# Sample-row accumulator copy: from a fourth transpose and per-block copies to one on-chip DMA, with the readers of that slab re-ordered

A Trainium2 kernel in raw Bass, reviewed for correctness before it was run.

## The reference

~~~python
import jax, jax.numpy as jnp
from jax import lax
import numpy as np
D_MODEL = 2048
BATCH = 1
SEQ = 256
DEPTH = 1
DEC_BATCH = 8
DEC_SEQ = 1
PAST_LEN = 2048
PAGE_SIZE = 128
N_MEM = 256
CHUNK = 128
GMLP_GROUPS = 6
GMLP_GROUP_DIM = 128
GMLP_WIDTH = GMLP_GROUPS * GMLP_GROUP_DIM
POOL_WINDOWS = (2, 4, 8, 16)
POOL_GROUPS = len(POOL_WINDOWS)
POOL_GROUP_DIM = 192
POOL_WIDTH = POOL_GROUPS * POOL_GROUP_DIM
POOL_STATE = max(POOL_WINDOWS) - 1
XA_HEADS = 4
XA_HEAD_DIM = 128
XA_WIDTH = XA_HEADS * XA_HEAD_DIM
N_BRANCHES = 3
IN_WIDTH = 2 * GMLP_WIDTH + POOL_WIDTH + XA_WIDTH + N_BRANCHES * D_MODEL
SPLITS = (GMLP_WIDTH, 2 * GMLP_WIDTH, 2 * GMLP_WIDTH + POOL_WIDTH,
          2 * GMLP_WIDTH + POOL_WIDTH + XA_WIDTH)
N_EXPERT_GROUPS = 4
EXPERTS_PER_GROUP = 8
N_EXPERTS = N_EXPERT_GROUPS * EXPERTS_PER_GROUP
TOP_K = 2
D_EXPERT = 512
EPS = 1e-6
kernel_name = "hybrid_gmlp_pool_memxattn_hmoe_step"
def rmsnorm(x, g):
    xf = x.astype(jnp.float32)
    y = xf * lax.rsqrt(jnp.mean(xf * xf, axis=-1, keepdims=True) + EPS)
    return (y * g.astype(jnp.float32)).astype(x.dtype)
def layernorm(x, g, b):
    xf = x.astype(jnp.float32)
    mu = jnp.mean(xf, axis=-1, keepdims=True)
    xc = xf - mu
    var = jnp.mean(xc * xc, axis=-1, keepdims=True)
    return (xc * lax.rsqrt(var + EPS) * g.astype(jnp.float32) + b.astype(jnp.float32)).astype(x.dtype)
def chunk_spatial_gate(u, v, w_s, b_s):
    bsz, L, _ = v.shape
    n_chunks = -(-L // CHUNK)
    pad = n_chunks * CHUNK - L
    vp = jnp.pad(v, ((0, 0), (0, pad), (0, 0))).reshape(bsz, n_chunks, CHUNK, GMLP_GROUPS, GMLP_GROUP_DIM)
    mask = jnp.tril(jnp.ones((CHUNK, CHUNK), dtype=bool))
    w = jnp.where(mask, w_s, 0).astype(v.dtype)
    mixed = jnp.einsum('gij,bcjgh->bcigh', w, vp) + b_s.T.astype(v.dtype)[None, None, :, :, None]
    mixed = mixed.reshape(bsz, n_chunks * CHUNK, GMLP_WIDTH)[:, :L]
    return u * mixed
def multi_scale_pool(p_ext, n_prefix, w_pool, pool_scale):
    T = p_ext.shape[1]
    pf = p_ext.astype(jnp.float32)
    cs = jnp.concatenate([jnp.zeros_like(pf[:, :1]), jnp.cumsum(pf, axis=1)], axis=1)
    t = jnp.arange(T)
    outs = []
    for g, w in enumerate(POOL_WINDOWS):
        lo_c, hi_c = g * POOL_GROUP_DIM, (g + 1) * POOL_GROUP_DIM
        hi = cs[:, 1:, lo_c:hi_c]
        lo = jnp.pad(cs[:, :T + 1 - w, lo_c:hi_c], ((0, 0), (w - 1, 0), (0, 0)))
        cnt = jnp.minimum(t + 1, w).astype(jnp.float32)[None, :, None]
        diff = ((hi - lo) / cnt - pf[:, :, lo_c:hi_c])[:, n_prefix:].astype(p_ext.dtype)
        outs.append(jnp.einsum('blc,cd->bld', diff, w_pool[g]))
    return jnp.concatenate(outs, axis=-1) * pool_scale
def memory_kv(mem, g_mem, w_mkv):
    bsz, m, _ = mem.shape
    kv = rmsnorm(mem, g_mem) @ w_mkv
    k, v = jnp.split(kv, 2, axis=-1)
    return (k.reshape(bsz, m, XA_HEADS, XA_HEAD_DIM), v.reshape(bsz, m, XA_HEADS, XA_HEAD_DIM))
def memory_attention(q, k, v):
    bsz, L = q.shape[0], q.shape[1]
    s = jnp.einsum('blhd,bmhd->bhlm', q * (XA_HEAD_DIM ** -0.5), k.astype(q.dtype)).astype(jnp.float32)
    p = jax.nn.softmax(s, axis=-1).astype(q.dtype)
    o = jnp.einsum('bhlm,bmhd->blhd', p, v.astype(q.dtype))
    return o.reshape(bsz, L, XA_WIDTH)
def mixer_block(x, mem_k, mem_v, pool_prefix, g_mix, w_in, ln_v_g, ln_v_b, w_s, b_s,
                w_pool, pool_scale, w_br_a, w_br_b, w_br_c, w_o):
    bsz, L, _ = x.shape
    xn = rmsnorm(x, g_mix)
    z = xn @ w_in
    u_pre, v_pre, p_in, q, gate_pre = jnp.split(z, SPLITS, axis=-1)
    u = jax.nn.gelu(u_pre, approximate=False)
    v = layernorm(jax.nn.gelu(v_pre, approximate=False), ln_v_g, ln_v_b)
    br_a = chunk_spatial_gate(u, v, w_s, b_s)
    if pool_prefix is None:
        n_prefix, p_ext = 0, p_in
    else:
        n_prefix = pool_prefix.shape[1]
        p_ext = jnp.concatenate([pool_prefix.astype(p_in.dtype), p_in], axis=1)
    br_b = multi_scale_pool(p_ext, n_prefix, w_pool, pool_scale)
    br_c = memory_attention(q.reshape(bsz, L, XA_HEADS, XA_HEAD_DIM), mem_k, mem_v)
    gates = jax.nn.sigmoid(gate_pre.astype(jnp.float32)).astype(x.dtype).reshape(bsz, L, N_BRANCHES, D_MODEL)
    merged = (gates[:, :, 0] * (br_a @ w_br_a) + gates[:, :, 1] * (br_b @ w_br_b)
              + gates[:, :, 2] * (br_c @ w_br_c))
    return x + merged @ w_o, v, p_ext[:, -POOL_STATE:]
def hierarchical_moe(x, g_ffn, w_rg, b_rg, w_re, b_re, w_gate, w_up, w_down):
    bsz, L, _ = x.shape
    xn = rmsnorm(x, g_ffn).reshape(bsz * L, D_MODEL)
    g_logits = (xn @ w_rg).astype(jnp.float32) + b_rg.astype(jnp.float32)
    g_probs = jax.nn.softmax(g_logits, axis=-1)
    grp = jnp.argmax(g_logits, axis=-1)
    p_grp = jnp.take_along_axis(g_probs, grp[:, None], axis=-1)
    e_logits = jnp.einsum('nd,gde->nge', xn, w_re).astype(jnp.float32) + b_re.astype(jnp.float32)
    e_sel = jnp.take_along_axis(e_logits, grp[:, None, None], axis=1)[:, 0]
    top_v, top_i = lax.top_k(e_sel, TOP_K)
    top_w = jax.nn.softmax(top_v, axis=-1) * p_grp
    flat_idx = grp[:, None] * EXPERTS_PER_GROUP + top_i
    combine = jnp.sum(jax.nn.one_hot(flat_idx, N_EXPERTS, dtype=jnp.float32) * top_w[..., None], axis=1)
    combine = combine.reshape(-1, N_EXPERT_GROUPS, EXPERTS_PER_GROUP).astype(x.dtype)
    out = jnp.zeros_like(xn)
    for g in range(N_EXPERT_GROUPS):
        h = jax.nn.silu(jnp.einsum('nd,edf->nef', xn, w_gate[g])) * jnp.einsum('nd,edf->nef', xn, w_up[g])
        out = out + jnp.einsum('nef,efd->nd', h * combine[:, g, :, None], w_down[g])
    return x + out.reshape(bsz, L, D_MODEL)
def setup_inputs(seed: int = 0) -> dict:
    key = jax.random.key(seed)
    ks = iter(jax.random.split(key, 48))
    f32 = jnp.float32
    def nrm(shape, scale):
        return jax.random.normal(next(ks), shape, f32) * scale
    def gain(shape):
        return 1.0 + 0.05 * jax.random.normal(next(ks), shape, f32)
    G, E = N_EXPERT_GROUPS, EXPERTS_PER_GROUP
    return {
        "x_prompt": nrm((BATCH, SEQ, D_MODEL), 1.0),
        "x_sample": nrm((DEC_BATCH, DEC_SEQ, D_MODEL), 1.0),
        "mem_prompt": nrm((BATCH, N_MEM, D_MODEL), 1.0),
        "cache_mem_k": nrm((DEPTH, DEC_BATCH, N_MEM, XA_HEADS, XA_HEAD_DIM), 1.0),
        "cache_mem_v": nrm((DEPTH, DEC_BATCH, N_MEM, XA_HEADS, XA_HEAD_DIM), 1.0),
        "state_pool": nrm((DEPTH, DEC_BATCH, POOL_STATE, POOL_WIDTH), 1.0),
        "g_mix": gain((DEPTH, D_MODEL)),
        "w_in": nrm((DEPTH, D_MODEL, IN_WIDTH), D_MODEL ** -0.5),
        "ln_v_g": gain((DEPTH, GMLP_WIDTH)),
        "ln_v_b": nrm((DEPTH, GMLP_WIDTH), 0.02),
        "w_s": nrm((DEPTH, GMLP_GROUPS, CHUNK, CHUNK), CHUNK ** -0.5),
        "b_s": gain((DEPTH, GMLP_GROUPS, CHUNK)),
        "w_pool": nrm((DEPTH, POOL_GROUPS, POOL_GROUP_DIM, POOL_GROUP_DIM), POOL_GROUP_DIM ** -0.5),
        "pool_scale": gain((DEPTH, POOL_WIDTH)),
        "g_mem": gain((DEPTH, D_MODEL)),
        "w_mkv": nrm((DEPTH, D_MODEL, 2 * XA_WIDTH), D_MODEL ** -0.5),
        "w_br_a": nrm((DEPTH, GMLP_WIDTH, D_MODEL), GMLP_WIDTH ** -0.5),
        "w_br_b": nrm((DEPTH, POOL_WIDTH, D_MODEL), POOL_WIDTH ** -0.5),
        "w_br_c": nrm((DEPTH, XA_WIDTH, D_MODEL), XA_WIDTH ** -0.5),
        "w_o": nrm((DEPTH, D_MODEL, D_MODEL), D_MODEL ** -0.5),
        "g_ffn": gain((DEPTH, D_MODEL)),
        "w_rg": nrm((DEPTH, D_MODEL, G), D_MODEL ** -0.5),
        "b_rg": nrm((DEPTH, G), 0.01),
        "w_re": nrm((DEPTH, G, D_MODEL, E), D_MODEL ** -0.5),
        "b_re": nrm((DEPTH, G, E), 0.01),
        "w_gate": nrm((DEPTH, G, E, D_MODEL, D_EXPERT), D_MODEL ** -0.5),
        "w_up": nrm((DEPTH, G, E, D_MODEL, D_EXPERT), D_MODEL ** -0.5),
        "w_down": nrm((DEPTH, G, E, D_EXPERT, D_MODEL), D_EXPERT ** -0.5),
        "g_final": gain((D_MODEL,)),
    }
def reference(x_prompt, x_sample, mem_prompt, cache_mem_k, cache_mem_v, state_pool,
              g_mix, w_in, ln_v_g, ln_v_b, w_s, b_s, w_pool, pool_scale, g_mem, w_mkv,
              w_br_a, w_br_b, w_br_c, w_o, g_ffn, w_rg, b_rg, w_re, b_re,
              w_gate, w_up, w_down, g_final):
    h_p, h_s = x_prompt, x_sample
    mk_p, mv_p, ps_p, ps_s, gv_s = [], [], [], [], []
    for l in range(DEPTH):
        mix_w = (g_mix[l], w_in[l], ln_v_g[l], ln_v_b[l], w_s[l], b_s[l], w_pool[l], pool_scale[l],
                 w_br_a[l], w_br_b[l], w_br_c[l], w_o[l])
        ffn_w = (g_ffn[l], w_rg[l], b_rg[l], w_re[l], b_re[l], w_gate[l], w_up[l], w_down[l])
        k_p, v_p = memory_kv(mem_prompt, g_mem[l], w_mkv[l])
        h_p, _, pool_p = mixer_block(h_p, k_p, v_p, None, *mix_w)
        h_p = hierarchical_moe(h_p, *ffn_w)
        h_s, v_s, pool_s = mixer_block(h_s, cache_mem_k[l], cache_mem_v[l], state_pool[l], *mix_w)
        h_s = hierarchical_moe(h_s, *ffn_w)
        mk_p.append(k_p)
        mv_p.append(v_p)
        ps_p.append(pool_p)
        ps_s.append(pool_s)
        gv_s.append(v_s)
    y_prompt = rmsnorm(h_p, g_final)
    y_sample = rmsnorm(h_s, g_final)
    return (y_prompt, y_sample, jnp.stack(mk_p), jnp.stack(mv_p), jnp.stack(ps_p),
            jnp.stack(ps_s), jnp.stack(gv_s))
_drawn_inputs = setup_inputs
def setup_inputs(seed=0):
    import zlib
    import numpy as np
    out = dict(_drawn_inputs(seed))
    spreads = {}
    factors = {'ln_v_b': 2.935, 'b_re': 8.39}
    for name, (base, spread) in spreads.items():
        noise = np.random.default_rng([zlib.crc32(name.encode()), seed]).standard_normal(out[name].shape)
        drawn = base * np.exp(spread * noise) if base else spread * noise
        out[name] = __import__('jax').numpy.asarray(drawn.astype(out[name].dtype))
    for name, factor in factors.items():
        out[name] = (out[name] * factor).astype(out[name].dtype)
    return out
~~~

## The kernel before

This version passed the check below.

Parts that the change does not touch are left out, as marked.

~~~python
import concourse.bass as bass
from concourse import mybir
from contextlib import ExitStack
F32 = mybir.dt.float32
F32R = mybir.dt.float32r
I32 = mybir.dt.int32
ALU = mybir.AluOpType
ACT = mybir.ActivationFunctionType
AX = mybir.AxisListType
P = 128
D = 2048
KT = D // P
TP, TS = 256, 8
T = TP + TS
TILES = ((0, P), (P, P), (TP, TS))
NM = 256
NH, DH = 4, 128
GG = 6
BW = GG * P
PG = 192
WINDOWS = (2, 4, 8, 16)
NST = 15
PAD = 16
NG, NE = 4, 8
NX = NG * NE
DE = 512
EPS = 1e-6
SCALE = float(DH) ** -0.5
CAP = 32
EPR = 4
ROUNDS = NX // EPR
CHUNK = 4096
CC = CHUNK // KT
FAR = 10000.0
N_MKV, N_Z, N_GRP = 4, 22, 8
N_OUT = N_Z + 8 * N_GRP
POOL_LO = 10
PIECES = 2
LN_SQRT = 1
LO_AFTER_LOAD = ((), (), (), (14,), (), (15,), (), (16,), (), (17, 18, 19), (), (20,), (21,), (), (), ())
Z_COLS = (768, 1024, 1280, 2304, 2560, 1536, 1792, 2048, 0, 256, 512)
GATE_COL = 2816
Z_V, Z_Q, Z_P, Z_U, Z_G = 8, 14, 18, 24, 30
Z_O = Z_G + 6 * N_GRP
Z_END = Z_O + 16
ESLOTS = 8
EORDER = (4, 5, 7, 6, 1, 0, 3, 2)
EARLY = 5
CPR = 24
CREDIT = ESLOTS
# ... lines 51 to 55 left out
A_MEM = _span(8)
A_X = _span(9)
A_KT = _span(4)
A_WS = _span(2)
A_VN = _span(6)
A_QN = _span(1)
A_QB = _span(TS)
A_SC = [_span(1), _span(1)]
A_ST = _span(2)
A_SS = _span(1)
A_SP = _span(1)
A_HEAD = []
# ... lines 68 to 71 left out
A_PN = _span(2)
A_MX = _span(5)
A_PL = _span(6)
A_O = _span(KT)
A_LT = _span(1)
A_POS = _span(1)
A_E = _n
AUX = 5
JPR = 22
JOB_LATE, JOB_PW, JOB_H, JOB_NEXT, JOB_S = 8, 11, 12, 13, (14, 17, 20)
S0, G0 = 32, 64
ACC = ((0, P, 0, P), (0, P, P, P), (S0, S0 + TS, TP - S0, S0 + TS))
HRING = 4
ROWS_AT = (0, P, 3 * P)
GF_BANK = (0, 1, 5, 0)
def branch_kernel(nc, io, outs):
    (x_prompt, x_sample, x_cols, mem_prompt, cache_k, cache_v, state_pool, g_mix, w_in, ln_v_g, ln_v_b,
     w_s, b_s, w_pool, pool_scale, g_mem, w_mkv, w_br_a, w_br_b, w_br_c, w_o, g_ffn, w_rg, b_rg,
     w_re, b_re, expert_chunks, g_final) = io
    (y_prompt, y_sample, new_k, new_v, new_st_p, new_st_s, new_gv) = outs
    ctx = ExitStack()
    with ctx:
        def sb(name, n, dt=F32):
            return ctx.enter_context(nc.sbuf_tensor(name, [P, n], dt))
        def sem(name):
            return ctx.enter_context(nc.semaphore(name))
# ... lines 98 to 101 left out
        side = sb("side", 17456)
        ident = sb("ident", P)
        small = sb("small", 272)
        npass_i = sb("npass_i", 1, I32)
        bank = [ctx.enter_context(nc.psum_tensor(f"bank{i}", [P, 512], F32)) for i in range(8)]
# ... lines 107 to 254 left out
        hrow = x_all.rearrange("p (t j c) -> p t j c", t=3, j=KT)
        def acc(t, c0, c1):
            return acc2[:, t, c0:c1] if t < 2 else x[S0:S0 + TS, 2, c0:c1]
        gmixc, gmemc = view(small, 0, KT), view(small, 16, KT)
# ... lines 259 to 293 left out
        merge_step = sem("merge_step")
        sq_blk, h_var, h_sqrt, lgt_ready, rows_last = (
            sem("sq_blk"), sem("h_var"), sem("h_sqrt"), sem("lgt_ready"), sem("rows_last"))
        sv_ready, sv_done, lg_ready = sem("sv_ready"), sem("sv_done"), sem("lg_ready")
        raw_full = [sem("raw0_full"), sem("raw1_full")]
        hi_done, lo_done, lo_pool, br_split, x_step = (
            sem("hi_done"), sem("lo_done"), sem("lo_pool"), sem("br_split"), sem("x_step"))
        sp_step, gffnr_in, xcol_in = sem("sp_step"), sem("gffnr_in"), [sem("xcol0_in"), sem("xcol1_in")]
        lg_exp_in, lg_exp = sem("lg_exp_in"), sem("lg_exp")
        hg_ready, acc_ready, p_hot, x_zero = sem("hg_ready"), sem("acc_ready"), sem("p_hot"), sem("x_zero")
        tri_ok, sel_ready, np_ready = sem("tri_ok"), sem("sel_ready"), sem("np_ready")
        e_used, p_ready, p_step, silu_done, h_ready, y_ready = (
            sem("e_used"), sem("p_ready"), sem("p_step"), sem("silu_done"), sem("h_ready"), sem("y_ready"))
        sq_done, f_var, f_sqrt, f_rms = sem("sq_done"), sem("f_var"), sem("f_sqrt"), sem("f_rms")
        half_full, gf_ready, gf_done = sem("half_full"), sem("gf_ready"), sem("gf_done")
        y_final, ya_final, fin_ready, fin_sq, y_zero = (
            sem("y_final"), sem("ya_final"), sem("fin_ready"), sem("fin_sq"), sem("y_zero"))
        def raw_count(n, g=0):
            if n < N_Z:
                return 16 * (n // 2 + 1)
            if n < N_OUT:
                return g * 96 + (16 * (N_Z // 2) + (96 if n - N_Z >= 6 else 16 * ((n - N_Z) // 2 + 1)))
            return 16 * (N_Z // 2) + 96 * N_GRP + 16 * ((n - N_OUT) // 2 + 1)
        def lo_after(n, g=0):
            if n < POOL_LO:
                return lo_done, PIECES * (n + 1)
            if n < N_Z:
# ... lines 321 to 332 left out
        MKV_SLOT = (1, 0, 3, 2)
# ... lines 334 to 336 left out
        def early_load(sp, n):
            c0 = Z_COLS[n // 2] + n % 2 * P
            sp.dma_start(raw[n % 2], win_v[:, :, c0:c0 + P]).then_inc(raw_full[n % 2], 16)
        def gate_load(sp, g, u):
            b = u % 2
            src = win_v[:, :, bass.ds(g * CC + (GATE_COL + u // 2 * D + b * P), P)]
            sp.dma_start(raw[b], src).then_inc(raw_full[b], 16)
        def branch_load(sp, cols, b):
            sp.dma_start(raw[b][:, 0:6, :], bra_v[:, :, cols]).then_inc(raw_full[b], 16)
            sp.dma_start(raw[b][:, 6:12, :], brb_v[:, :, cols]).then_inc(raw_full[b], 16)
            sp.dma_start(raw[b][:, 12:16, :], brc_v[:, :, cols]).then_inc(raw_full[b], 16)
        block = ctx.enter_context(nc.Block())
        @block.sync
        def _(sp):
# ... lines 351 to 353 left out
            sp.dma_start(x[:, 0, :], x_prompt[0, 0:P, :]).then_inc(x_in, 16)
            sp.dma_start(x[:, 1, :], x_prompt[0, P:TP, :]).then_inc(x_in, 16)
            sp.wait_ge(x_zero, 1)
            sp.dma_start(x[0:TS, 2, :], x_sample[:, 0, :]).then_inc(x_in, 16)
# ... lines 358 to 376 left out
            def residual(k):
                sp.dma_start(hcol[:, k % HRING:k % HRING + 2, :], x_cols[:, k:k + 2, :]).then_inc(xcol_in[k // 2 % 2], 16)
            def expert_load(c, round_of):
                s = EORDER[c % ESLOTS]
# ... lines 381 to 429 left out
            for i in range(4):
                t, cols = i // 2, slice(i % 2 * 1024, (i % 2 + 1) * 1024)
                sp.wait_ge(y_final, i + 1)
                if i == 3:
                    sp.wait_ge(ya_final, 1)
                sp.dma_start(y_prompt[0, t * P:(t + 1) * P, cols], acc2[:, t, cols]).then_inc(y_out, 16)
            sp.wait_ge(y_final, 5)
            sp.wait_ge(ya_final, 2)
# ... lines 438 to 440 left out
        def _(pool):
            nc.gpsimd.memset(ident[:, :], 0.0).then_inc(pool_chain, 1)
            pool.wait_ge(pool_chain, 1)
            nc.gpsimd.affine_select(out=ident[:, :], in_=ident[:, :], compare_op=ALU.not_equal, fill=1.0, base=0,
                                    pattern=[[-1, P]], channel_multiplier=1).then_inc(id_ok, 1)
            nc.gpsimd.memset(x[:, 2, :], 0.0).then_inc(x_zero, 1)
            pool.wait_ge(x_zero, 1)
            pool.dma_start(x[G0:G0 + 1, 2, :], g_final.rearrange("(o n) -> o n", o=1)).then_inc(gfin_in, 16)
            for t in range(2):
                pool.wait_ge(mem_in[t], 16)
# ... lines 451 to 465 left out
            nc.gpsimd.iota(rc, pattern=[[0, 4], [1, 16]], base=1, channel_multiplier=0,
                           allow_small_or_imprecise_dtypes=True).then_inc(rc_ok, 1)
            pool.wait_ge(const_in, 64)
            nc.gpsimd.affine_select(out=wsN, in_=wsN, compare_op=ALU.is_ge, fill=0.0, base=0,
# ... lines 470 to 528 left out
            nc.gpsimd.iota(cut2, pattern=[[1, NE]], base=2 - (NE - 1), channel_multiplier=0,
                           allow_small_or_imprecise_dtypes=True).then_inc(tri_ok, 1)
            nc.gpsimd.iota(cut1, pattern=[[1, NE]], base=1 - (NE - 1), channel_multiplier=0,
                           allow_small_or_imprecise_dtypes=True).then_inc(tri_ok, 1)
            nc.gpsimd.iota(cidx, pattern=[[1, CAP]], base=0, channel_multiplier=0,
                           allow_small_or_imprecise_dtypes=True).then_inc(tri_ok, 1)
            nc.gpsimd.iota(rev, pattern=[[-1, NE]], base=NE, channel_multiplier=0,
                           allow_small_or_imprecise_dtypes=True).then_inc(tri_ok, 1)
            nc.gpsimd.iota(thr, pattern=[[CAP, 9]], base=0, channel_multiplier=0,
                           allow_small_or_imprecise_dtypes=True).then_inc(tri_ok, 1)
            nc.gpsimd.memset(ones, 1.0).then_inc(pool_chain, 1)
            pool.wait_ge(pool_chain, 3)
            nc.gpsimd.affine_select(out=tri, in_=ones, compare_op=ALU.is_gt, fill=0.0, base=0,
                                    pattern=[[1, P]], channel_multiplier=-1).then_inc(tri_ok, 1)
            nc.gpsimd.memset(PwT, 0.0).then_inc(y_ready, 1)
            nc.gpsimd.affine_select(out=before_me, in_=ones[:, 0:NE * NE].rearrange("p (i j) -> p i j", i=NE),
                                    compare_op=ALU.is_gt, fill=0.0, base=0, pattern=[[1, NE], [-1, NE]],
                                    channel_multiplier=0).then_inc(tri_ok, 1)
        @block.scalar
        def _(act):
            with nc.allow_non_contiguous_dma(reason="per-channel gains, 64 bytes a partition"):
                act.dma_start(gmemc, g_mem[0].rearrange("(p j) -> p j", j=KT)).then_inc(gcol_in, 16)
                act.dma_start(gmixc, g_mix[0].rearrange("(p j) -> p j", j=KT)).then_inc(gcol_in, 16)
            chain = [0]
            def link(ins):
                chain[0] += 1
                ins.then_inc(act_chain, 1)
                act.wait_ge(act_chain, chain[0])
            act.wait_ge(ss_zero, 3)
            for t in range(2):
                act.wait_ge(mem_in[t], 16)
                link(nc.scalar.activation(trunk[:, 0:D], mem[:, t, :], ACT.Square, accum_out=ssm[:, t:t + 1]))
                act.wait_ge(mem_var, t + 1)
                nc.scalar.activation(rm[:, t:t + 1], ssm[:, t:t + 1], ACT.Sqrt).then_inc(mem_sqrt, 1)
            act.wait_ge(x_in, 48)
            for t, (_, n) in enumerate(TILES):
                link(nc.scalar.activation(trunk[0:n, 0:D], x[0:n, t, :], ACT.Square, accum_out=ssx[0:n, t:t + 1]))
            act.wait_ge(x_var, 1)
            nc.scalar.activation(rx, ssx, ACT.Sqrt).then_inc(x_sqrt, 1)
# ... lines 568 to 570 left out
            def split_hi(b, count, used):
                act.wait_ge(raw_full[b], count)
                act.wait_ge(*used)
                for p in range(PIECES):
                    js = slice(p * KT // PIECES, (p + 1) * KT // PIECES)
                    nc.scalar.activation(w_hi[b][:, js, :], raw[b][:, js, :], ACT.Copy).then_inc(hi_done, 1)
            def next_hi(n):
                k = n - Z_V + 2
                split_hi(k % 2, raw_count(k), (z_ready, n + 1))
            for n in range(Z_V):
# ... lines 581 to 583 left out
                dst = (kvK if c < 2 else kvV)[:, t, (c % 2) * CC:(c % 2 + 1) * CC]
                nc.scalar.activation(dst, ps[:, 0:CC], ACT.Copy).then_inc(z_done, 1)
            split_hi(1, raw_count(1), (z_ready, Z_V))
            for n in range(Z_V, Z_Q):
                next_hi(n)
                nc.scalar.activation(vT[:, n - Z_V, :], take_z(n)[:, 0:T], ACT.Gelu).then_inc(z_done, 1)
            for n in range(Z_Q, Z_P):
                next_hi(n)
                nc.scalar.activation(qT[:, n - Z_Q, :], take_z(n)[:, 0:T], ACT.Copy).then_inc(z_done, 1)
            for n in range(Z_P, Z_U):
                if n == Z_P + LN_SQRT:
                    act.wait_ge(ln_var, 1)
                    nc.scalar.activation(lvar, lvar, ACT.Sqrt).then_inc(ln_sqrt, 1)
                next_hi(n)
                nc.scalar.activation(pT[:, n - Z_P, PAD:PAD + T], take_z(n)[:, 0:T], ACT.Copy).then_inc(z_done, 1)
            def row_squares(k):
                act.wait_ge(aux_ready, A_O + k + 1)
                ps = bank[2 + (A_O + k) % AUX]
                for t, (_, n) in enumerate(TILES):
                    c0 = ROWS_AT[t]
                    nc.scalar.activation(sq_rows[0:n, t, :], ps[0:n, c0:c0 + P], ACT.Square, scale=D ** -0.5,
                                         accum_out=ssk[0:n, t, k:k + 1]).then_inc(sq_blk, 1)
            def exp_head(hd):
                act.wait_ge(negm_ready, hd + 1 + (hd > 1))
                if hd == 0:
                    act.wait_ge(kv_out, 64)
                ps = bank[2 + A_SC[hd] % AUX]
                for t in range(2):
                    ins = nc.scalar.activation(Pp[hd % 2][t],
                                               ps[:, t * NM:(t + 1) * NM], ACT.Exp, bias=negm[:, t:t + 1],
                                               scale=SCALE, accum_out=rs[:, t:t + 1])
                    if t == 0:
                        link(ins)
# ... lines 617 to 623 left out
            nc.scalar.activation(Ps[0:32, :], bank[2 + A_SS % AUX][0:32, 0:256], ACT.Exp, bias=snegm[0:32],
                                 scale=SCALE, accum_out=srs[0:32]).then_inc(exp_done, 1)
            take_u(Z_U)
            take_u(Z_U + 1)
# ... lines 628 to 641 left out
            act.wait_ge(gffnr_in, 16)
            for k in range(KT):
                if k + 2 < KT:
                    split_hi(k % 2, raw_count(N_OUT + k + 2), (z_ready, Z_O + k + 1))
                act.wait_ge(z_done, Z_O + k + 1)
                if k >= 2:
                    act.wait_ge(lg_ready, k - 1)
                nc.scalar.activation(hgT[:, k % 2, :], hcol[:, k % HRING, :], ACT.Copy, scale=gffnr[:, k:k + 1]).then_inc(hg_ready, 1)
                row_squares(k)
            act.wait_ge(h_var, 1)
            nc.scalar.activation(rh, ssh, ACT.Sqrt, bias=eps_col).then_inc(h_sqrt, 1)
            ps = bank[2 + (A_O + KT - 1) % AUX]
            nc.scalar.activation(x[0:TS, 2, D - P:D], ps[0:TS, 3 * P:4 * P], ACT.Copy)
            nc.scalar.activation(x[S0:S0 + TS, 2, D - P:D], ps[S0:S0 + TS, 2 * P:3 * P], ACT.Copy)
            nc.scalar.activation(x[:, 0:2, D - P:D], ps[:, 0:2 * P].rearrange("p (t c) -> p t c", t=2),
                                 ACT.Copy).then_inc(rows_last, 1)
            act.wait_ge(lg_exp_in, 1)
            nc.scalar.activation(r4[0], r4[0], ACT.Exp).then_inc(lg_exp, 1)
            act.wait_ge(z_ready, Z_END)
            for n in range(4):
                act.wait_ge(gf_ready, n + 1)
                nc.scalar.activation(gfin[:, n * 512:(n + 1) * 512], bank[GF_BANK[n]][:, :], ACT.Copy).then_inc(gf_done, 1)
            act.wait_ge(lg_exp_in, 2)
            nc.scalar.activation(r1[5], r1[5], ACT.Exp).then_inc(lg_exp, 1)
            for t in range(2):
                nc.scalar.activation(acc2[:, t, :], x[:, t, :], ACT.Copy).then_inc(acc_ready, 1)
            act.wait_ge(np_ready, 1)
            npass = act.value_load(npass_i[0:1, 0:1], min_val=1, max_val=9)
            with act.Fori(0, npass) as k:
                with act.Fori(0, ROUNDS) as r:
# ... lines 672 to 674 left out
                    for n in range(4):
                        act.wait_ge(e_used, it * CPR + (CREDIT + 18 + 2 * n))
                        if n == 3:
                            act.wait_ge(sq_done, it * 9 + 10)
                        nc.scalar.activation(y[:, n, :], bank[2 + n][:, :], ACT.Copy).then_inc(y_ready, 1)
                        if n == 0:
                            nc.scalar.activation(ssf[:, 2:3], eps_col, ACT.Sqrt)
                        for t, (p0, p1, _, _) in enumerate(ACC):
                            if n == 3:
                                break
                            q = 3 * n + t
                            act.wait_ge(aux_done, it * JPR + (A_E + JOB_S[n] + t + 1))
                            act.wait_ge(sq_done, it * 9 + (q + 1))
                            nc.scalar.activation(y[p0:p1, 3, :], acc(t, n * 512, (n + 1) * 512), ACT.Square,
                                                 scale=D ** -0.5, accum_out=ssh4[p0:p1, t, n:n + 1]).then_inc(sq_done, 1)
            act.wait_ge(f_var, 1)
            for t, (p0, p1, _, _) in enumerate(ACC):
                act.wait_ge(fin_ready, t + 1)
                nc.scalar.activation(y[p0:p1, t, :], bank[2 + t][p0:p1, :], ACT.Square, scale=D ** -0.5,
                                     accum_out=ssf[p0:p1, t:t + 1]).then_inc(fin_sq, 1)
                act.wait_ge(fin_sq, t + 1)
                nc.scalar.activation(rx[p0:p1, t:t + 1], ssf[p0:p1, t:t + 1], ACT.Sqrt,
                                     bias=ss_most[p0:p1, t:t + 1]).then_inc(f_sqrt, 1)
            act.wait_ge(f_rms, 2)
            nc.scalar.activation(acc2[:, 1, 1024:1536], acc2[:, 1, 1024:1536], ACT.Copy, scale=rx[:, 1:2]).then_inc(ya_final, 1)
            act.wait_ge(f_rms, 3)
            nc.scalar.activation(acc(2, 0, 1536), acc(2, 0, 1536), ACT.Copy, scale=rx[S0:S0 + TS, 2:3]).then_inc(ya_final, 1)
        @block.vector
        def _(dve):
# ... lines 704 to 711 left out
            V = nc.vector
# ... lines 713 to 728 left out
            def split_x(job, ins_of, hi, lo):
# ... lines 730 to 736 left out
                V.tensor_tensor(lo, p, hi, ALU.subtract).then_inc(aux_done, 1)
            def take_x4(job, q, t0):
                ps = take(job)
                if job > A_X + 1:
# ... lines 741 to 745 left out
            for t in range(2):
# ... lines 747 to 750 left out
                V.tensor_scalar(xs[:, t, :], mem[:, t, :], rm[:, t:t + 1], None, ALU.mult).then_inc(xs_ready, 1)
            def take_t4(job, dst, gain, q, t0):
                ps = take(job)
                V.tensor_tensor(dst[:, 4 * q:4 * q + 4, t0:t0 + P], ps[:, :].rearrange("p (j t) -> p j t", j=4),
# ... lines 755 to 828 left out
            def head_out(hd):
                ps = take(A_HEAD[hd])
                V.tensor_copy(PpT_flat[hd % 2], ps[:, :]).then_inc(aux_done, 1)
                ps = take(A_HEAD[hd] + 1)
                V.tensor_copy(brT[:, 12 + hd, 0:TP], ps[:, 0:TP]).then_inc(aux_done, 1)
            for b in range(TS):
                dve.wait_ge(cache_in[b % 2], 16 * (b // 2 + 1))
# ... lines 836 to 912 left out
            link(V.tensor_tensor(m8, ps[:, 0:GG * TS].rearrange("p (g t) -> p g t", g=GG),
                                 bs[:, :, 0:1].to_broadcast([P, GG, TS]), ALU.add))
            V.tensor_tensor(brT[:, 0:GG, TP:T], brT[:, 0:GG, TP:T], m8, ALU.mult).then_inc(aux_done, 1)
            for k in range(GG):
                ps = take(A_PL + k)
                V.tensor_scalar(brT[:, GG + k, :], ps[:, 0:T], pscale[:, k:k + 1], None, ALU.mult).then_inc(aux_done, 1)
            dve.wait_ge(sv_ready, 1)
            V.tensor_copy(brT[:, 12:16, TP:T], bank[7][:, 0:32].rearrange("p (h b) -> p h b", h=NH)).then_inc(sv_done, 1)
            split_lo(N_Z + 1)
            with dve.Fori(0, N_GRP) as g:
# ... lines 923 to 937 left out
                    V.tensor_tensor(gp[:, 0, :], gp[:, 3, :], gp[:, 2, :], ALU.add).then_inc(merge_step, 1)
                    dve.wait_ge(merge_step, g * 12 + (6 * b + 5))
                    if b == 0:
                        dve.wait_ge(br_split, 2)
                    V.tensor_copy(mg_hi_f[:, bass.ds(g * (2 * T) + b * T, T)], gp[:, 0, :]).then_inc(merge_step, 1)
                    dve.wait_ge(merge_step, g * 12 + (6 * b + 6))
                    V.tensor_tensor(mg_lo_f[:, bass.ds(g * (2 * T) + b * T, T)], gp[:, 0, :],
                                    mg_hi_f[:, bass.ds(g * (2 * T) + b * T, T)], ALU.subtract).then_inc(merged, 1)
            def take_rows(k):
                ps = take(A_O + k)
                dve.wait_ge(sq_blk, 3 * (k + 1))
                cols = slice(k * P, (k + 1) * P)
                V.tensor_copy(x[0:TS, 2, cols], ps[0:TS, 3 * P:4 * P])
                V.tensor_copy(x[S0:S0 + TS, 2, cols], ps[S0:S0 + TS, 2 * P:3 * P])
                V.tensor_copy(x[:, 0:2, cols], ps[:, 0:2 * P].rearrange("p (t c) -> p t c", t=2)).then_inc(aux_done, 1)
            for k in range(KT):
                dve.wait_ge(xcol_in[k // 2 % 2], 16 * (k // 4 + 1))
                dve.wait_ge(z_ready, Z_O + k + 1)
                V.tensor_tensor(hcol[:, k % HRING, :], hcol[:, k % HRING, :], bank[k % 2][:, 0:T], ALU.add).then_inc(z_done, 1)
                if k + 2 < KT:
                    split_lo(N_OUT + k + 2)
                if k < KT - 1:
                    take_rows(k)
            dve.wait_ge(lg_ready, KT)
            V.tensor_copy(lgT[0:36, :], bank[7][0:36, 0:T]).then_inc(lgt_ready, 1)
            dve.wait_ge(sq_blk, 3 * KT)
# ... lines 964 to 969 left out
            link(V.tensor_tensor(lg, ps[:, 0:3 * 36].rearrange("p (t c) -> p t c", t=3),
                                 rh.unsqueeze(2).to_broadcast([P, 3, 36]), ALU.mult))
            dve.wait_ge(rows_last, 1)
            dve.nop().then_inc(aux_done, 1)
            V.tensor_tensor(lg, lg, lgb.unsqueeze(1).to_broadcast([P, 3, 36]), ALU.add).then_inc(aux_done, 1)
# ... lines 975 to 1041 left out
            link(V.tensor_tensor(esel, esel, e2, ALU.add))
            for p1, t0, t1 in ((P, 0, 2), (TS, 2, 3)):
                n = t1 - t0
                hot = ohg[0:p1, t0:t1].unsqueeze(3).to_broadcast([p1, n, NG, NE])
                V.tensor_tensor(comb[0:p1, t0:t1], hot, esel[0:p1, t0:t1].unsqueeze(2).to_broadcast([p1, n, NG, NE]),
                                ALU.mult).then_inc(sel_ready, 1)
            dve.wait_ge(sel_ready, 4)
# ... lines 1049 to 1053 left out
            npass = dve.value_load(npass_i[0:1, 0:1], min_val=1, max_val=9)
            with dve.Fori(0, npass) as k:
                with dve.Fori(0, ROUNDS) as r:
                    it = k * ROUNDS + r
                    def add(n, job):
                        for t, (p0, p1, _, _) in enumerate(ACC):
                            dve.wait_ge(aux_ready, it * JPR + (A_E + job + t + 1))
                            xv = acc(t, n * 512, (n + 1) * 512)
                            V.tensor_tensor(xv, xv, bank[7 - (job + t) % 2][p0:p1, :], ALU.add).then_inc(aux_done, 1)
                    for q in range(1, 8):
                        take_gather(q, it * JPR, q)
                    dve.wait_ge(acc_ready, 2)
                    for t, (p0, p1, _, _) in enumerate(ACC):
                        dve.wait_ge(aux_ready, it * JPR + (A_E + JOB_LATE + t + 1))
                        V.tensor_copy(acc(t, 3 * 512, D), bank[2 + t][p0:p1, :]).then_inc(aux_done, 1)
                    dve.wait_ge(aux_ready, it * JPR + (A_E + JOB_PW + 1))
                    V.tensor_copy(PwT, bank[7 - JOB_PW % 2][:, 0:T]).then_inc(aux_done, 1)
                    slot_hot(bass.ds(r * EPR + EPR, EPR), it + 2)
                    slot_weights(bass.ds(r * EPR + EPR, EPR))
                    dve.wait_ge(silu_done, it + 1)
                    dve.wait_ge(e_used, it * CPR + (CREDIT + 16))
                    V.tensor_tensor(h.rearrange("s j p -> s (j p)"), hs, bank[1][:, :], ALU.mult).then_inc(h_ready, 1)
                    dve.wait_ge(aux_ready, it * JPR + (A_E + JOB_H + 1))
                    V.tensor_copy(hT.rearrange("p j s -> p (j s)"), bank[7 - JOB_H % 2][:, :]).then_inc(aux_done, 1)
                    take_gather(0, it * JPR, JOB_NEXT)
# ... lines 1079 to 1086 left out
            V.tensor_scalar(ss_most, ss_most, EPS, None, ALU.add).then_inc(f_var, 1)
            dve.wait_ge(gf_done, 4)
            for t, (p0, p1, _, _) in enumerate(ACC):
                link(V.tensor_tensor(acc(t, 0, 1536), acc(t, 0, 1536), gfin[p0:p1, 0:1536], ALU.mult))
            def root(t):
                p0, p1, _, _ = ACC[t]
                dve.wait_ge(f_sqrt, t + 1)
                V.reciprocal(rx[p0:p1, t:t + 1], rx[p0:p1, t:t + 1]).then_inc(f_rms, 1)
                dve.wait_ge(f_rms, t + 1)
            def scale(t, c0, c1):
                return V.tensor_scalar(acc(t, c0, c1), acc(t, c0, c1), rx[:, t:t + 1], None, ALU.mult)
            def scale_last(t):
                p0, p1, _, _ = ACC[t]
                return V.scalar_tensor_tensor(out=acc(t, 1536, D), in0=bank[2 + t][p0:p1, :], scalar=rx[p0:p1, t:t + 1],
                                              in1=gfin[p0:p1, 1536:D], op0=ALU.mult, op1=ALU.mult)
            root(0)
            scale(0, 0, 1024).then_inc(y_final, 1)
            scale(0, 1024, 1536)
            scale_last(0).then_inc(y_final, 1)
            root(1)
            scale(1, 0, 1024).then_inc(y_final, 1)
            scale_last(1).then_inc(y_final, 1)
            root(2)
            scale_last(2).then_inc(y_final, 1)
        @block.tensor
        def _(pe):
# ... lines 1113 to 1201 left out
            def sample_q(b):
                ps = aux(A_QB + b)
                mm(ps[:, :], ident[0:TS, b:b + 1].to_broadcast([TS, P]), qn[0:TS, :], start=True, stop=True).then_inc(aux_ready, 1)
            def scores(hd):
                ps = aux(A_SC[hd])
# ... lines 1207 to 1281 left out
            for t in range(2):
                for i in range(2):
                    ps, n = aux(A_MX + 2 * t + i), 4 - 2 * i
                    for g in range(n):
                        ins = mm(ps[:, g * P:(g + 1) * P], vN[:, t, (4 * i + g) * P:(4 * i + g + 1) * P], wsT[:, 4 * i + g, :],
                                 start=True, stop=True)
                    ins.then_inc(aux_ready, 1)
            sample_out(6)
            ps = aux(A_MX + 4)
            pe.wait_ge(dg_ready, 1)
            for g in range(GG):
                ins = mm(ps[:, g * TS:(g + 1) * TS], vN[0:TS, 2, g * P:(g + 1) * P], dg[0:TS, g, :], start=True, stop=True)
            ins.then_inc(aux_ready, 1)
            pe.wait_ge(diff_ready, 1)
            pe.wait_ge(pool_in, 128)
            for k in range(GG):
# ... lines 1298 to 1301 left out
                parts = (((0, P, lo, 0),), ((0, 64, lo, P), (64, P, hi, 0)), ((0, P, hi, 64),))[k % 3]
                for o0, o1, ins_of, c0 in parts:
                    for i, (kb, p0, p1) in enumerate(ins_of):
                        ins = mm(ps[o0:o1, 0:T], wp[p0:p1, kb, c0:c0 + o1 - o0], diff[p0:p1, kb, :], start=i == 0, stop=i == 1)
                ins.then_inc(aux_ready, 1)
            sample_out(7)
            pe.wait_ge(aux_done, A_PL + 6)
            pe.wait_ge(sv_done, 1)
            with pe.Fori(0, N_GRP) as g:
                for u in range(6):
                    pe.wait_ge(z_done, g * 6 + (Z_G + u - 1))
                    three_products(bank[u % 2], u % 2, xn_hi, xn_lo, 0, KT, lo_after(N_Z + u, g)).then_inc(z_ready, 1)
                pe.wait_ge(br_split, 2)
                for b in range(2):
                    pe.wait_ge(merged, g * 2 + (b + 1))
                    for i, (k0, k1) in enumerate(((0, 6), (6, 12), (12, 16))):
                        ins = three_products(bank[2 + 3 * b + i], b, br_hi, br_lo, k0, k1,
                                             lo_after(N_Z + 6 + b, g))
                    ins.then_inc(br_ready, 1)
            pe.wait_ge(merged, 2 * N_GRP)
            def out_rows(k):
                ps = aux(A_O + k)
                pe.wait_ge(z_done, Z_O + k + 1)
                for at, t0, cnt in ((0, 0, P), (P, P, P), (2 * P, TP - S0, S0 + TS), (3 * P, TP, TS)):
                    ins = tr(ps[0:cnt, at:at + P], hcol[:, k % HRING, t0:t0 + cnt], ident[:, :])
                ins.then_inc(aux_ready, 1)
            def logits(k):
                pe.wait_ge(hg_ready, k + 1)
                mm(bank[7][0:36, 0:T], wr[:, k, :], hgT[:, k % 2, :], start=k == 0, stop=k == KT - 1).then_inc(lg_ready, 1)
            def beside(k):
                def rows(j):
                    if k == 0 and j >= KT - 2:
                        pe.wait_ge(merged, 2 * N_GRP + j + 3 - KT)
                    if k and j == 8:
                        out_rows(k - 1)
                    if k and j == 12:
                        logits(k - 1)
# ... lines 1339 to 1344 left out
                                   beside(k)).then_inc(z_ready, 1)
            out_rows(KT - 1)
            logits(KT - 1)
            ps = aux(A_LT)
            pe.wait_ge(lgt_ready, 1)
            for t, (t0, cnt) in enumerate(TILES):
                ins = tr(ps[0:cnt, t * 36:(t + 1) * 36], lgT[0:36, t0:t0 + cnt], ident[0:36, 0:36])
            ins.then_inc(aux_ready, 1)
            pe.wait_ge(rows_last, 1)
            pe.wait_ge(aux_done, A_O + KT)
            pe.wait_ge(gfin_in, 16)
            def gain_rows(n):
                mm(bank[GF_BANK[n]][:, :], ident[:, G0:G0 + 1].to_broadcast([P, P]), x[:, 2, n * 512:(n + 1) * 512],
                   start=True, stop=True).then_inc(gf_ready, 1)
            gain_rows(0)
            gain_rows(1)
            for t, (_, _, _, cnt) in enumerate(ACC):
                mm(bank[2 + t][0:cnt, :], ident[:, 0:cnt], x[:, t, 3 * 512:D], start=True, stop=False)
            pe.wait_ge(aux_done, A_LT + 1)
            gain_rows(2)
            pe.wait_ge(sel_ready, 2)
            pe.wait_ge(tri_ok, 9)
            ps = aux(A_POS)
            mm(ps[:, 0:4 * NX], tri, sel4, start=True, stop=False)
            for u in range(3):
                ins = mm(ps[:, (u + 1) * NX:4 * NX].rearrange("p (t x) -> p t x", x=NX), ones,
                         self_[:, u, :].unsqueeze(1).to_broadcast([P, 3 - u, NX]), start=False, stop=u == 2)
            ins.then_inc(aux_ready, 1)
            pe.wait_ge(gf_done, 1)
            gain_rows(3)
            def gather(q, base, job):
                pe.wait_ge(aux_done, base + (A_E + job - 1))
                ps = bank[7 - job % 2]
                for jj in range(2):
                    for t in range(3):
                        ins = mm(ps[:, jj * P:(jj + 1) * P], hrow[:, t, 2 * q + jj, :], Prf[:, t, :],
                                 start=t == 0, stop=t == 2)
                ins.then_inc(aux_ready, 1)
            pe.wait_ge(p_step, 1)
            gather(0, 0, 0)
            pe.wait_ge(np_ready, 1)
            npass = pe.value_load(npass_i[0:1, 0:1], min_val=1, max_val=9)
            pe.wait_ge(aux_done, A_E + 1)
            pe.wait_ge(gf_done, 4)
            with pe.Fori(0, npass) as k:
                with pe.Fori(0, ROUNDS) as r:
# ... lines 1391 to 1394 left out
                    def scatter_late():
                        pe.wait_ge(y_ready, it * 4 + 1)
                        pe.wait_ge(y_zero, 1)
                        for t, (_, _, t0, cnt) in enumerate(ACC):
                            mm(bank[2 + t][0:cnt, :], PwT[:, t0:t0 + cnt], y[:, 3, :], start=False,
                               stop=True).then_inc(aux_ready, 1)
                    def last_columns(t):
                        cnt = ACC[t][3]
                        rows = acc2[:, t, 3 * 512:D] if t < 2 else x[:, 2, 3 * 512:D]
                        mm(bank[2 + t][0:cnt, :], ident[:, 0:cnt], rows, start=True, stop=False)
                    def scatter(n):
                        for t, (_, _, t0, cnt) in enumerate(ACC):
                            ps = eaux(JOB_S[n] + t)
                            if t == 0:
                                pe.wait_ge(y_ready, it * 4 + (n + 2))
                            mm(ps[0:cnt, :], PwT[:, t0:t0 + cnt], y[:, n, :], start=True, stop=True).then_inc(aux_ready, 1)
                    for c in range(CPR):
                        s = EORDER[c % ESLOTS]
# ... lines 1413 to 1448 left out
                        for jj in range(2):
                            if jj and c == CPR - 1:
                                last_columns(2)
                                pe.wait_ge(half_full, it * 16 + 16)
                            for e in range(EPR):
                                sl = slice(e * CAP, (e + 1) * CAP)
# ... lines 1455 to 1463 left out
            for t, (_, _, t0, cnt) in enumerate(ACC):
                mm(bank[2 + t][0:cnt, :], PwT[:, t0:t0 + cnt], y[:, 3, :], start=False, stop=True).then_inc(fin_ready, 1)
_INS = ["x_prompt", "x_sample", "x_cols", "mem_prompt", "cache_mem_k", "cache_mem_v", "state_pool", "g_mix", "w_in", "ln_v_g",
        "ln_v_b", "w_s", "b_s", "w_pool", "pool_scale", "g_mem", "w_mkv", "w_br_a", "w_br_b", "w_br_c", "w_o", "g_ffn",
        "w_rg", "b_rg", "w_re", "b_re", "expert_chunks", "g_final"]
_OUTS = [(1, 256, 2048), (8, 1, 2048), (1, 1, 256, 4, 128), (1, 1, 256, 4, 128), (1, 1, 15, 768), (1, 8, 15, 768),
# ... lines 1470 to 1484 left out
def kernel(**inputs):
# ... lines 1486 to 1492 left out
    for name in _INS:
        a = _np.ascontiguousarray(inputs[name])
        arrays[f"in_{name}"] = a
        ins.append(nc.dram_tensor(f"in_{name}", a.shape, mybir.dt.from_np(a.dtype), kind="ExternalInput").ap())
    for i, shape in enumerate(_OUTS):
        outs.append(nc.dram_tensor(f"out_{i}", shape, F32, kind="ExternalOutput").ap())
# ... lines 1499 to 1502 left out
~~~

## The change

The kernel needs the eight sample rows twice in `x[:, 2, :]`: at partitions 0..7 for the expert gather, and at 32..39 as the running accumulator `acc(2)`. The old code built the second copy with a 40-row transpose per column block and an extra Vector copy. The new code transposes each tile once and lets one Pool-queue DMA copy rows 0..7 to rows 32..39 when all columns are in place. A new semaphore `acc2_in` holds back the consumers, and the `g_final` broadcast reads only partitions 64..127 so that it can run beside the DMA.

~~~diff
--- before.py
+++ after.py
@@ -81,9 +81,8 @@
 JOB_LATE, JOB_PW, JOB_H, JOB_NEXT, JOB_S = 8, 11, 12, 13, (14, 17, 20)
 S0, G0 = 32, 64
 ACC = ((0, P, 0, P), (0, P, P, P), (S0, S0 + TS, TP - S0, S0 + TS))
 HRING = 4
-ROWS_AT = (0, P, 3 * P)
 GF_BANK = (0, 1, 5, 0)
 def branch_kernel(nc, io, outs):
     (x_prompt, x_sample, x_cols, mem_prompt, cache_k, cache_v, state_pool, g_mix, w_in, ln_v_g, ln_v_b,
      w_s, b_s, w_pool, pool_scale, g_mem, w_mkv, w_br_a, w_br_b, w_br_c, w_o, g_ffn, w_rg, b_rg,
@@ -304,9 +303,9 @@
         tri_ok, sel_ready, np_ready = sem("tri_ok"), sem("sel_ready"), sem("np_ready")
         e_used, p_ready, p_step, silu_done, h_ready, y_ready = (
             sem("e_used"), sem("p_ready"), sem("p_step"), sem("silu_done"), sem("h_ready"), sem("y_ready"))
         sq_done, f_var, f_sqrt, f_rms = sem("sq_done"), sem("f_var"), sem("f_sqrt"), sem("f_rms")
-        half_full, gf_ready, gf_done = sem("half_full"), sem("gf_ready"), sem("gf_done")
+        half_full, gf_ready, gf_done, acc2_in = sem("half_full"), sem("gf_ready"), sem("gf_done"), sem("acc2_in")
         y_final, ya_final, fin_ready, fin_sq, y_zero = (
             sem("y_final"), sem("ya_final"), sem("fin_ready"), sem("fin_sq"), sem("y_zero"))
         def raw_count(n, g=0):
             if n < N_Z:
@@ -543,8 +542,10 @@
             nc.gpsimd.memset(PwT, 0.0).then_inc(y_ready, 1)
             nc.gpsimd.affine_select(out=before_me, in_=ones[:, 0:NE * NE].rearrange("p (i j) -> p i j", i=NE),
                                     compare_op=ALU.is_gt, fill=0.0, base=0, pattern=[[1, NE], [-1, NE]],
                                     channel_multiplier=0).then_inc(tri_ok, 1)
+            pool.wait_ge(rows_last, 1)
+            pool.dma_start(x[S0:S0 + TS, 2, :], x[0:TS, 2, :]).then_inc(acc2_in, 16)
         @block.scalar
         def _(act):
             with nc.allow_non_contiguous_dma(reason="per-channel gains, 64 bytes a partition"):
                 act.dma_start(gmemc, g_mem[0].rearrange("(p j) -> p j", j=KT)).then_inc(gcol_in, 16)
@@ -599,10 +600,9 @@
             def row_squares(k):
                 act.wait_ge(aux_ready, A_O + k + 1)
                 ps = bank[2 + (A_O + k) % AUX]
                 for t, (_, n) in enumerate(TILES):
-                    c0 = ROWS_AT[t]
-                    nc.scalar.activation(sq_rows[0:n, t, :], ps[0:n, c0:c0 + P], ACT.Square, scale=D ** -0.5,
+                    nc.scalar.activation(sq_rows[0:n, t, :], ps[0:n, t * P:(t + 1) * P], ACT.Square, scale=D ** -0.5,
                                          accum_out=ssk[0:n, t, k:k + 1]).then_inc(sq_blk, 1)
             def exp_head(hd):
                 act.wait_ge(negm_ready, hd + 1 + (hd > 1))
                 if hd == 0:
@@ -650,10 +650,9 @@
                 row_squares(k)
             act.wait_ge(h_var, 1)
             nc.scalar.activation(rh, ssh, ACT.Sqrt, bias=eps_col).then_inc(h_sqrt, 1)
             ps = bank[2 + (A_O + KT - 1) % AUX]
-            nc.scalar.activation(x[0:TS, 2, D - P:D], ps[0:TS, 3 * P:4 * P], ACT.Copy)
-            nc.scalar.activation(x[S0:S0 + TS, 2, D - P:D], ps[S0:S0 + TS, 2 * P:3 * P], ACT.Copy)
+            nc.scalar.activation(x[0:TS, 2, D - P:D], ps[0:TS, 2 * P:3 * P], ACT.Copy)
             nc.scalar.activation(x[:, 0:2, D - P:D], ps[:, 0:2 * P].rearrange("p (t c) -> p t c", t=2),
                                  ACT.Copy).then_inc(rows_last, 1)
             act.wait_ge(lg_exp_in, 1)
             nc.scalar.activation(r4[0], r4[0], ACT.Exp).then_inc(lg_exp, 1)
@@ -946,10 +945,9 @@
             def take_rows(k):
                 ps = take(A_O + k)
                 dve.wait_ge(sq_blk, 3 * (k + 1))
                 cols = slice(k * P, (k + 1) * P)
-                V.tensor_copy(x[0:TS, 2, cols], ps[0:TS, 3 * P:4 * P])
-                V.tensor_copy(x[S0:S0 + TS, 2, cols], ps[S0:S0 + TS, 2 * P:3 * P])
+                V.tensor_copy(x[0:TS, 2, cols], ps[0:TS, 2 * P:3 * P])
                 V.tensor_copy(x[:, 0:2, cols], ps[:, 0:2 * P].rearrange("p (t c) -> p t c", t=2)).then_inc(aux_done, 1)
             for k in range(KT):
                 dve.wait_ge(xcol_in[k // 2 % 2], 16 * (k // 4 + 1))
                 dve.wait_ge(z_ready, Z_O + k + 1)
@@ -1062,8 +1060,9 @@
                             V.tensor_tensor(xv, xv, bank[7 - (job + t) % 2][p0:p1, :], ALU.add).then_inc(aux_done, 1)
                     for q in range(1, 8):
                         take_gather(q, it * JPR, q)
                     dve.wait_ge(acc_ready, 2)
+                    dve.wait_ge(acc2_in, 16)
                     for t, (p0, p1, _, _) in enumerate(ACC):
                         dve.wait_ge(aux_ready, it * JPR + (A_E + JOB_LATE + t + 1))
                         V.tensor_copy(acc(t, 3 * 512, D), bank[2 + t][p0:p1, :]).then_inc(aux_done, 1)
                     dve.wait_ge(aux_ready, it * JPR + (A_E + JOB_PW + 1))
@@ -1321,10 +1320,10 @@
             pe.wait_ge(merged, 2 * N_GRP)
             def out_rows(k):
                 ps = aux(A_O + k)
                 pe.wait_ge(z_done, Z_O + k + 1)
-                for at, t0, cnt in ((0, 0, P), (P, P, P), (2 * P, TP - S0, S0 + TS), (3 * P, TP, TS)):
-                    ins = tr(ps[0:cnt, at:at + P], hcol[:, k % HRING, t0:t0 + cnt], ident[:, :])
+                for t, (t0, cnt) in enumerate(TILES):
+                    ins = tr(ps[0:cnt, t * P:(t + 1) * P], hcol[:, k % HRING, t0:t0 + cnt], ident[:, :])
                 ins.then_inc(aux_ready, 1)
             def logits(k):
                 pe.wait_ge(hg_ready, k + 1)
                 mm(bank[7][0:36, 0:T], wr[:, k, :], hgT[:, k % 2, :], start=k == 0, stop=k == KT - 1).then_inc(lg_ready, 1)
@@ -1353,14 +1352,14 @@
             pe.wait_ge(rows_last, 1)
             pe.wait_ge(aux_done, A_O + KT)
             pe.wait_ge(gfin_in, 16)
             def gain_rows(n):
-                mm(bank[GF_BANK[n]][:, :], ident[:, G0:G0 + 1].to_broadcast([P, P]), x[:, 2, n * 512:(n + 1) * 512],
+                mm(bank[GF_BANK[n]][:, :], ident[G0:P, G0:G0 + 1].to_broadcast([P - G0, P]), x[G0:P, 2, n * 512:(n + 1) * 512],
                    start=True, stop=True).then_inc(gf_ready, 1)
             gain_rows(0)
             gain_rows(1)
-            for t, (_, _, _, cnt) in enumerate(ACC):
-                mm(bank[2 + t][0:cnt, :], ident[:, 0:cnt], x[:, t, 3 * 512:D], start=True, stop=False)
+            for t in range(2):
+                mm(bank[2 + t][:, :], ident[:, :], x[:, t, 3 * 512:D], start=True, stop=False)
             pe.wait_ge(aux_done, A_LT + 1)
             gain_rows(2)
             pe.wait_ge(sel_ready, 2)
             pe.wait_ge(tri_ok, 9)
@@ -1371,8 +1370,10 @@
                          self_[:, u, :].unsqueeze(1).to_broadcast([P, 3 - u, NX]), start=False, stop=u == 2)
             ins.then_inc(aux_ready, 1)
             pe.wait_ge(gf_done, 1)
             gain_rows(3)
+            pe.wait_ge(acc2_in, 16)
+            mm(bank[4][0:S0 + TS, :], ident[:, 0:S0 + TS], x[:, 2, 3 * 512:D], start=True, stop=False)
             def gather(q, base, job):
                 pe.wait_ge(aux_done, base + (A_E + job - 1))
                 ps = bank[7 - job % 2]
                 for jj in range(2):
~~~

## The check

The check is the build for the chip, then a run in the instruction-level simulator with its race detector on. The run must end, and the outputs must be finite and agree with the reference within bounds. The ways it can end:

A. it passes
B. a data race: two accesses to the same memory (SBUF, PSUM or DRAM) that nothing orders, a PSUM bank conflict among them
C. a semaphore race: a wait that different increments can meet, or an increment or clear that is not ordered with a wait and can change what the wait sees
D. deadlock or hang: instructions wait on each other for ever, whether the build finds the cycle, the simulator stops, or the run times out
E. NaN or inf turns up in an output or on the way
F. wrong values: finite, but they differ from the reference by more than the check allows
G. a read of memory that was never written or still holds another tile's data, or an access out of bounds
H. the build refuses the kernel: no space, an operand or instruction that the hardware rules do not allow, or a check of the builder such as low-precision accumulation
I. the chip stops the program with an error

## The review, before the run

**DMA source, `x[0:TS, 2, :]`.** Vector writes columns of blocks 0..14 in `take_rows`. ScalarE writes block 15 just before the copy that carries `rows_last`. Pool waits only `rows_last`, so the Vector writes need a transitive path.
- ScalarE passes `act.wait_ge(h_var, 1)` before its block-15 copies.
- `h_var` stands for the reduced sums. Its increment must sit in the omitted lines after `dve.wait_ge(sq_blk, 3 * KT)`, which follow every `take_rows` in Vector order.
- The chain is Vector, `h_var`, ScalarE, `rows_last`, Pool.
- The first copy of each pair has no increment of its own. The passing version relied on the same in-order completion.
- Nothing writes rows 0..7 afterwards, so a slow DMA read meets no later write.

**DMA destination, `x[32:40, 2, :]`.** The accesses after `rows_last`, up to the end of the expert loop, are:
- `gain_rows` 0..3 formerly read all 128 partitions. They now read `x[G0:P, 2, ...]`, which is disjoint from 32..39.
- The early loop over banks 2 and 3 reads only `x[:, 0]` and `x[:, 1]`.
- The bank 4 seed reads all of `x[:, 2, 1536:]`. It now follows `pe.wait_ge(acc2_in, 16)`.
- `gather(0, 0, 0)`, all loop gathers and `last_columns(2)` come later in PE order.
- Vector's first write of `acc(2)` follows `dve.wait_ge(acc2_in, 16)`. The later `add` calls follow it in program order.
- ScalarE's squares of `acc(2)` follow `aux_done` from those adds.

**Counts.** One DMA adds 16 to `acc2_in` and both waits ask for 16, the full count that the Trainium skill's "DMA: Bandwidth & Descriptors" requires. The Vector wait repeats every trip and stays satisfied. `rows_last` still rises once. `sq_blk` still rises three times per block, and `aux_ready` and `aux_done` once per job.

**Deadlock.** The wait and DMA are the last Pool instructions, so they hold back no other Pool work. `rows_last` needs neither `acc2_in` nor the expert loop. PE has issued everything that ScalarE and Vector need for `rows_last` before it waits on `acc2_in`. No cycle is visible.

**PSUM banks.** `GF_BANK[2] = 5` paired with the `A_LT + 1` wait fits `A_LT` in bank 5, so the last `A_O` job is in bank 4 and `A_POS` in bank 6. PE has waited `rows_last`, so ScalarE has finished reading bank 4 before the seed. The moved seed sits between no other users of bank 4: `gain_rows(3)` writes bank 0 and the position counts go to bank 6. Its `start=True, stop=False` group is still opened before `scatter_late` adds with `start=False`.

**The 64-row matmul.** `ident[64:128, 64]` is 1 at partition 64 and 0 below it. Rows 65..127 of the slab are zero from `memset(x[:, 2, :], 0.0)`, so the product is still `g_final`. Start partition 64 is a legal row position. The skill's "PSUM — Partial Sum Buffer" warns about different row tiles writing one bank at once. Here bank 5's earlier writer is finished at the `A_LT + 1` wait, and bank 0 is guarded by `gf_done`.

**Layout.** `out_rows` now writes three blocks at `t * P`. `row_squares`, `take_rows` and the last ScalarE copies all read the sample rows from `2 * P:3 * P`, partitions 0..7. No visible line still reads `3 * P`, and `ROWS_AT` has no other visible user. No reader covers unwritten PSUM.

**Numerics.** The DMA copies fp32 bits of the same transposed values, so the accumulator starts equal to the old one. Before the DMA, rows 32..39 hold the memset zeros, so no read finds uninitialised bytes.

**Resources.** One more semaphore, against the 256 on the core, of which some are reserved. The on-chip copy has matching shapes of [8, 2048] and contiguous rows.

**Least trust:** the single Pool wait on `rows_last`, because the Vector writes are traced here through `h_var`, whose increment is in omitted lines. The need for all of `sq_blk` before that sum leaves little doubt about its place.

A 91%, B 4%, C 1%, D 1%, E 0.5%, F 1%, G 0.5%, H 0.7%, I 0.3%.

Forecast: A.

## The result

The version passed the check. It also gave the right result on a Trainium2 chip.

## An earlier try

An earlier version of this change failed with a data race:

~~~text
RaceCondition: Single-core race (core 0)
READ(x_all) without proper synchronization with prior op WRITE(x_all) that updates acc2_in to 16, but this READ only waited on acc2_in >= 0. The prior op is SDMA packets on SWDGE queue 0 (qPoolDynamic) engines 0,1,2,3,4,5,6,7 (#48 on engine 0).
Prior Instruction I-787 :  PL DMACopy wait:S[rows_last]>=1 out=[dt.float32@x_all_set+200704:[[6144, 8], [1, 2048]]] in=[dt.float32@x_all_set+4096:[[6144, 8], [1, 2048]]] queue=qPoolDynamic mode=Copy oob_is_err=True cce_op=AluOpType.bypass single_packet=False ant_dge_precooked=False  update:S[acc2_in]+=16
Current Instruction I-5554 :  PE Matmult wait:S[gfin_in]>=16 out=[dt.float32@bank0_set:[[512, 128], [1, 512]]] in=[dt.float32@x_all_set+4096:[[6144, 128], [1, 512]], dt.float32@ident_set+64:[[128, 128], [0, 128]]] start_tensor_calc=True stop_tensor_calc=True tile_size=(128, 128) tile_position=(0, 0)  update:S[gf_ready]++1
~~~

From that version to this one:

~~~diff
--- before.py
+++ after.py
@@ -1347,19 +1347,19 @@
             ps = aux(A_LT)
             pe.wait_ge(lgt_ready, 1)
             for t, (t0, cnt) in enumerate(TILES):
                 ins = tr(ps[0:cnt, t * 36:(t + 1) * 36], lgT[0:36, t0:t0 + cnt], ident[0:36, 0:36])
             ins.then_inc(aux_ready, 1)
             pe.wait_ge(rows_last, 1)
             pe.wait_ge(aux_done, A_O + KT)
             pe.wait_ge(gfin_in, 16)
             def gain_rows(n):
-                mm(bank[GF_BANK[n]][:, :], ident[:, G0:G0 + 1].to_broadcast([P, P]), x[:, 2, n * 512:(n + 1) * 512],
+                mm(bank[GF_BANK[n]][:, :], ident[G0:P, G0:G0 + 1].to_broadcast([P - G0, P]), x[G0:P, 2, n * 512:(n + 1) * 512],
                    start=True, stop=True).then_inc(gf_ready, 1)
             gain_rows(0)
             gain_rows(1)
             for t in range(2):
                 mm(bank[2 + t][:, :], ident[:, :], x[:, t, 3 * 512:D], start=True, stop=False)
             pe.wait_ge(aux_done, A_LT + 1)
             gain_rows(2)
             pe.wait_ge(sel_ready, 2)
             pe.wait_ge(tri_ok, 9)
~~~

## Which parts matter

Each of these was run through the same check:

- the change without its part at lines 950 to 1066 (from `V.tensor_copy(x[0:TS, 2, cols], ps[0:TS, 3 * P:4 * P])`) of the kernel before: gave wrong values ("output 0 (1, 256, 2048): relative error 1.962e-06 (under 2e-2 is asked for); farthest at (0, 209, 910): 0.34136345982551575 for 0.34138116240501404 / output 1 (8, 1, 2048): relative error 1.342e+00 (under 2e-2 is asked for); farthest at (2, 0, 1228): -3.3423008918762207 for 3.5393126010894775 / output 2 (1, 1, 256, 4, 128): relative error 2.800e-06 (under 2e-2 is asked for); farthest at (0, 0, 93, 1, 44): 4.058969020843506 for 4.059002876281738")
- the change without its part at lines 1361 to 1375 (from `for t, (_, _, _, cnt) in enumerate(ACC):`) of the kernel before: failed with a data race ("RaceCondition: Single-core race (core 0) / READ(x_all) without proper synchronization with prior op WRITE(x_all) that updates acc2_in to 16, but this READ only waited on acc2_in >= 0. The prior op is SDMA packets on SWDGE queue 0 (qPoolDynamic) engines 0,1,2,3,4,5,6,7 (#48 on engine 0). / Prior Instruction I-787 :  PL DMACopy wait:S[rows_last]>=1 out=[dt.float32@x_all_set+200704:[[6144, 8], [1, 2048]]] in=[dt.float32@x_all_set+4096:[[6144, 8], [1, 2048]]] queue=qPoolDynamic mode=Copy oob_is_err=True cce_op=AluOpType.bypass single_packet=False ant_dge_pre")

## Why

`acc(2)` is now filled by one asynchronous copy, `pool.dma_start(x[S0:S0 + TS, 2, :], x[0:TS, 2, :]).then_inc(acc2_in, 16)`. Any access to rows 32..39 of that slab after `rows_last` must either be ordered behind `acc2_in` or keep off those rows. `rows_last` does not give that order, because it releases the DMA and PE's gain matmuls alike.

**`gain_rows`.** The earlier try decides this. It read `x[:, 2, n * 512:(n + 1) * 512]` over 128 partitions.
- The report names a Matmult into `bank0_set` reading `x_all_set+4096:[[6144, 128], [1, 512]]`, which is columns 0..511 and so `gain_rows(0)`.
- The DMA writes at `x_all_set+200704`. Since 200704 = 4096 + 32 * 6144, that is row 32, inside the read.
- Column 64 of `ident` is zero at rows 32..39, so the product did not depend on those bytes as long as they were finite. It was a race all the same.
- The fix reads `x[G0:P, ...]` and `ident[G0:P, ...]`. That keeps partition 64, which holds `g_final`, and the zero rows 65..127. The gain calls therefore need no wait for `acc2_in`.

**The seed of bank 4.** Its operand `x[:, 2, 3 * 512:D]` includes rows 32..39, so it moved behind `pe.wait_ge(acc2_in, 16)`. The run without the part at lines 1361 to 1375 puts the seed back in the early loop and drops PE's wait; it raced on `acc2_in`. The printed report stops before the current instruction, so it does not show which read was caught. Without that wait `gather(0, 0, 0)`, which reads all partitions of the slab, would be unordered too. With it, every later gather and `last_columns(2)` follow in PE order. PE's `rows_last` wait covers ScalarE's last read of that bank.

**Vector's writes of `acc(2)`.** They follow `dve.wait_ge(acc2_in, 16)`. They also follow PE: the late copies wait for `aux_ready` from `scatter_late`, which PE issues after its own wait. The run without lines 950 to 1066 lacks the Vector wait as well. It was reported for wrong values and not for a race, which agrees with the PE path being enough. Removing that wait alone was not run.

**The DMA's source.** The Vector copies of blocks 0..14 reach Pool through `h_var`, which ScalarE waits for before the block 15 copies that lead to `rows_last`. The increment of `h_var` is in omitted lines. The race detector's silence supports the chain.

**The new column layout.** `out_rows` writes the sample tile at `2 * P:3 * P`, and `row_squares`, `take_rows` and the final ScalarE copies must agree. The run without the `take_rows` edit shows a mismatch. Vector read columns `3 * P:4 * P`, which the new transposes do not write, so `x[0:TS, 2, :]` got other contents and the DMA carried them on. Output 1 had relative error 1.342e+00. The prompt path was untouched, and output 0 stayed at 1.962e-06. A slip in `row_squares` alone was not run.

**Progress.** The DMA is Pool's last printed work, so its wait delays nothing else on Pool. PE has passed `rows_last` before it waits for `acc2_in`. One transfer raises the semaphore by 16 and both waits ask for 16.

Not settled: whether the Vector wait is needed at all, and the exact line that posts `h_var`.

## On a chip

The check counts a PSUM bank conflict as a race, and it reported none. On a chip it would matter too: the Trainium skill's "PSUM — Partial Sum Buffer" says colliding accesses to one bank and quadrant are not arbitrated and raise an error. The result shown states that this version also gave the right values on a Trainium2 chip.

## The review in hindsight

The forecast was right. The deciding step was the list of accesses to rows 32..39 after `rows_last`: "They now read `x[G0:P, 2, ...]`, which is disjoint from 32..39", together with the seed that "now follows `pe.wait_ge(acc2_in, 16)`". The earlier try lacked the first of these protections and the run without lines 1361 to 1375 lacked the second; each failed with a race on `acc2_in`.

The review put the least trust in the `h_var` chain. That was reasonable: PE also waits for `aux_done`, which covers those Vector copies, while Pool's new wait is on `rows_last` alone and the increment of `h_var` is in omitted lines. The narrow operand of `gain_rows` had no wait on `acc2_in` to fall back on, and the review did not say that a full-partition read there would race even though the identity column multiplies those rows by zero. It also credited the Vector wait with ordering `acc(2)` without noting that `aux_ready` from PE, posted after PE's own wait, already gives that order.

## What to carry to other kernels

When a synchronous copy becomes a DMA, list every instruction whose operand covers the destination rows, including matmuls that multiply those rows by zero: the race detector counts the read, not its effect on the result. A semaphore that releases the DMA does not order its other waiters against the DMA; those that touch the destination need an order against it, for example behind its completion count, directly or through another engine, or an operand that leaves those partitions out. When a PSUM layout is repacked, change every reader with the writer, since a reader left at the old columns here gave finite wrong values in output 1, while outputs 0 and 2 stayed close to the reference; the printed message stops there.
